# A change to a kernel

A Trainium2 kernel in raw Bass. Each change is traced through the code before it is run; then its result is given, and at the end why.

## The inputs

From the reference program:

~~~python
D_MODEL = 1024
BATCH = 1
SEQ = 256
DEPTH = 2
N_NSA_HEADS = 8
N_NSA_KV = 2
NSA_GROUP = N_NSA_HEADS // N_NSA_KV
N_SB_HEADS = 4
N_FOX_HEADS = 4
HEAD_DIM = D_MODEL // (N_NSA_HEADS + N_SB_HEADS + N_FOX_HEADS)
MIX_WIDTH = (N_NSA_HEADS + N_SB_HEADS + N_FOX_HEADS) * HEAD_DIM
ROPE_DIM = HEAD_DIM // 4
ROPE_THETA = 500000.0
CMP_BLOCK = 32
CMP_STRIDE = 16
CMP_HIDDEN = HEAD_DIM
SEL_BLOCK = 64
SEL_TOPK = 16
WINDOW = 512
Q_BLOCK = 128
SEL_Q_BLOCK = 32
MEM_LEN = 256
N_MEM_HEADS = 4
MEM_HEAD_DIM = 64
D_FF = 2816
CONV_WIDTH = 3
EPS = 1e-6
NSA_Q = N_NSA_HEADS * HEAD_DIM
NSA_KV = N_NSA_KV * HEAD_DIM
NSA_GATES = 3 * N_NSA_HEADS
SB_W = N_SB_HEADS * HEAD_DIM
FOX_W = N_FOX_HEADS * HEAD_DIM
IN_COLS = NSA_Q + 6 * NSA_KV + NSA_GATES + 3 * SB_W + 3 * FOX_W + N_FOX_HEADS
GRID_W = 64
CTX_LEN = 256
N_MIXERS = 2
RET_HEADS = 4
RET_QK_DIM = D_MODEL // RET_HEADS
RET_V_DIM = 2 * D_MODEL // RET_HEADS
RET_CHUNK = 128
DECAY_EXP_FWD = 5.0
DECAY_EXP_BWD = 5.5
def setup_inputs(seed=0):
    out = dict(first_inputs(seed))
    for name, value in second_inputs(seed + 1).items():
        if name != "x":
            out[name + "_2"] = value
    return out
def setup_inputs(seed=0):
    import zlib
    import numpy as np
    out = dict(_drawn_inputs(seed))
    spreads = {}
    factors = {'norm_mix': 3.144,
     'b_forget': 3.522,
     'cmp_pe_k': 8.0,
     'norm_cross': 8.0,
     'norm_mem': 8.0,
     'conv_b': 4.748,
     'norm_mix_2': 3.9,
     'norm_ffn_2': 6.535,
     'final_norm_2': 2.715}
    for name, (base, spread) in spreads.items():
        noise = np.random.default_rng([zlib.crc32(name.encode()), seed]).standard_normal(out[name].shape)
        drawn = base * np.exp(spread * noise) if base else spread * noise
        out[name] = __import__('jax').numpy.asarray(drawn.astype(out[name].dtype))
    for name, factor in factors.items():
        out[name] = (out[name] * factor).astype(out[name].dtype)
    return out
~~~

## The kernel

This version passes the check below. Parts that the changes do not touch are left out, as marked.

~~~python
import numpy as np
from contextlib import ExitStack
import concourse.bass as bass
from concourse import mybir
S = 256
D = 1024
KB = D // 128
DEPTH = 2
DH = 64
D_FF = 2816
FB = D_FF // 128
NC_BLK = 16
N_CMP = 15
CMP_L = 32
# ... lines 15 to 17 left out
PIECE = 1024
RING = 8
LAG = 5
RET_HEADS = 4
FIRST = ["qkv", "mkv", "out", "mq", "mo", "up", "down"]
ORDER = [8, 15, 9, 10, 0, 1, 2, 3, 16, 17, 4, 5, 11, 12, 18, 19, 6, 7, 13, 14, 20, 21]
MIX = len(ORDER) // 2
STAGES = [("qkv", 0, 2 * MIX, 0), ("mkv", 0, 4, 0), ("out", 0, 8, 0), ("mq", 0, 2, 0), ("mo", 0, 2, 1),
# ... lines 26 to 32 stand in the diff
def stage_table():
    table, r, p, j = [], 0, 0, 0
    for name, i, n, ada in STAGES:
# ... lines 36 to 41 left out
TABLE, N_STREAM = stage_table()
def next_piece(st, i, s):
    return i * st["per"] + (st["base"] + s * (st["per"] // 2))
def piece_place(st, i, s):
    if type(i) is int and i == 0:
        return st["r0"] + s
    return i * st["per"] + (st["base"] - st["per"] + s * (st["per"] // 2))
# ... lines 49 to 61 left out
V_PE = _take(DEPTH * 2 * CMP_L)
# ... lines 63 to 67 left out
V_FINAL1 = _take(KB)
NV = _v[0]
_v[0] = 0
C_ONES = _take(128)
C_EPS = _take(1)
C_ID = _take(128)
# ... lines 74 to 121 left out
    rot = -1.0 * (p == f + 64) + 1.0 * (p == f - 64)
# ... lines 123 to 129 left out
        own = np.where(i >= j, np.exp(np.maximum(i - j, 0) * lf), 0) + np.where(j >= i, np.exp(np.maximum(j - i, 0) * lb), 0)
# ... lines 131 to 135 left out
        self.eng, self.sem, self.n, self.i, self.per = eng, sem, 0, None, 0
    def value(self):
        return self.n if self.i is None else self.i * self.per + self.n
    def link(self, ins):
        ins.then_inc(self.sem, 1)
        self.n += 1
        self.eng.wait_ge(self.sem, self.value())
    def enter(self, i, per):
        self.i, self.per, self.n_in = i, per, self.n
# ... lines 145 to 147 left out
def transformer(nc, xT_d, memT_d, ctxT_d, cond_d, stream_d, vecs_d, const_d, rope1_d, rope2_d, decay_d,
# ... lines 149 to 152 left out
    with ctx:
        def sb(name, shape, dt=F32):
            return ctx.enter_context(nc.sbuf_tensor(name, shape, dt))
        def sem(name):
            return ctx.enter_context(nc.semaphore(name))
        ring = sb("ring", [128, RING, PIECE])
        WH = sb("WH", [128, 2, PIECE], F32R)
        WL = sb("WL", [128, 2, PIECE], F32R)
        x = sb("x", [128, KB, S])
        AH = sb("AH", [128, KB, 2, S], F32R)
        AL = sb("AL", [128, KB, 2, S], F32R)
        scr = sb("scr", [128, 8, S])
        scr1, scr2 = scr[:, 0:4, :], scr[:, 4:8, :]
        rms = sb("rms", [128, S])
        rstd = sb("rstd", [128, S])
        rstd_m = sb("rstd_m", [128, S])
        vecs = sb("vecs", [128, NV])
# ... lines 170 to 193 left out
        cv = sb("cv", [128, 2, S])
        prod = sb("prod", [128, S])
        PcT = prod
# ... lines 197 to 203 stand in the diff
        def at(name, shape, kb, dt=F32):
            return nc.alloc_sbuf_tensor_at(name, shape, dt, offset=arena_at + kb * 1024)
        P = at("P", [128, 22, S], 0)
# ... lines 207 to 221 left out
        FH = at("FH", [128, FB, S], 0, F32R)
        FL = at("FL", [128, FB, S], 22, F32R)
# ... lines 224 to 232 stand in the diff
        og = ybuf
        accs = ctx.enter_context(nc.psum_tensor("accs", [128, 4, 512], F32))
        projs = ctx.enter_context(nc.psum_tensor("projs", [128, 2, 512], F32))
        acc = [accs[:, i, :] for i in range(4)]
        proj = [projs[:, i, :] for i in range(2)]
        ob = [ctx.enter_context(nc.psum_tensor(f"ob{i}", [128, 512], F32)) for i in range(2)]
        misc = ob[1]
        ident = const[:, C_ID:C_ID + 128]
        ones = const[:, C_ONES:C_ONES + 128]
        eps = const[:, C_EPS:C_EPS + 1]
        in_x, in_x2, in_mem, in_vec, in_ones, in_const, in_ctx = (
            sem(n) for n in ("in_x", "in_x2", "in_mem", "in_vec", "in_ones", "in_const", "in_ctx"))
        in_rope1, in_rope2, in_gw, in_w1v, in_w1k, in_w2 = (
            sem(n) for n in ("in_rope1", "in_rope2", "in_gw", "in_w1v", "in_w1k", "in_w2"))
        in_decay = [sem("in_decay0"), sem("in_decay1")]
        arrived = [sem(f"arrived{r}") for r in range(RING)]
        loaded = sem("loaded")
        consumed = sem("consumed")
        wh_ready = sem("wh_ready")
        mm_done = sem("mm_done")
        bank_free = [sem("bank_free0"), sem("bank_free1")]
        sq_ready, sq_used, rms_ready = sem("sq_ready"), sem("sq_used"), sem("rms_ready")
        t_ready, nh_ready, nl_ready = sem("t_ready"), sem("nh_ready"), sem("nl_ready")
        x_ready = sem("x_ready")
        a_chain, v_chain, p_chain = sem("a_chain"), sem("v_chain"), sem("p_chain")
# ... lines 258 to 260 left out
        rope_mm, cos_done, rope_done = sem("rope_mm"), sem("cos_done"), sem("rope_done")
        turn_mm, turned = sem("turn_mm"), sem("turned")
        kb_ready, part_mm, part_ready, hid_mm, hid_ready, cmp_mm, kc_ready, vc_ready, zero_ready = (
            sem(n) for n in ("kb_ready", "part_mm", "part_ready", "hid_mm", "hid_ready", "cmp_mm", "kc_ready", "vc_ready", "zero_ready"))
        st_mm, st_ready, cs_mm, cs_ready, ce_ready, pc_ready, pct_mm, pct_ready = (
            sem(n) for n in ("st_mm", "st_ready", "cs_mm", "cs_ready", "ce_ready", "pc_ready", "pct_mm", "pct_ready"))
        sc_ready, max_ready, exp_ready, p_ready, t_mm, pt_ready, pv_done = (
            sem(n) for n in ("sc_ready", "max_ready", "exp_ready", "p_ready", "t_mm", "pt_ready", "pv_done"))
        ln_ready, sp_ready, cut_ready = (sem(n) for n in ("ln_ready", "sp_ready", "cut_ready"))
# ... lines 270 to 278 stand in the diff
        def units_first():
            out = [dict(kind="soft", b=j, q=j, k=8 + branch, v=2 * (branch - 1), gate=3 * j + branch, first=False)
# ... lines 281 to 299 left out
        def mod_of(layer, c):
            return mod[:, 48 * layer + KB * c:48 * layer + KB * c + KB]
        def is_first(step):
            return type(step) is int and step == 0
        def loop(eng, steps, step, chain=None, per=0, peel=False):
# ... lines 305 to 351 left out
        def _(act):
            A = nc.scalar.activation
            chain = Chain(act, a_chain)
            n = dict(norm=0, split=0, x=0, q=0, u=0, soft=0, stick=0, o=0, tap=0, pair=0, ret=0)
# ... lines 356 to 362 stand in the diff
                        if last and s == 1 and tail:
                            tail()
                        act.wait_ge(mm_done, i * 2 + (st["p0"] + s + 1))
# ... lines 366 to 375 left out
                if after:
                    for i in range(st["steps"]):
                        step(i, i + 1 == st["steps"])
# ... lines 379 to 385 stand in the diff
                A(FH[:, step, :], prod[:], ACT.Copy).then_inc(fh_ready, 1)
            def copy_to(dst, scale=1.0):
                def evac(i, s):
                    A(dst(i * 2 + s), proj[s][:, 0:S], ACT.Copy, scale=scale).then_inc(bank_free[s], 1)
                return evac
            def square(src, m, kb):
                if kb >= 4:
                    act.wait_ge(sq_used, 8 * m + kb - 3)
                A(scr1[:, kb % 4, :], src[:, kb, :], ACT.Square).then_inc(sq_ready, 1)
            def squares(blocks):
                def go():
                    act.preload_act_table(ACT.Sqrt)
                    for kb in range(KB):
                        x_is(n["x"] + kb // blocks + 1)
                        square(x, n["norm"], kb)
                return go
            def root():
                act.wait_ge(sq_used, 8 * n["norm"] + 8)
                A(rms[:], misc[:, 0:S], ACT.Sqrt, bias=eps, scale=1.0 / D).then_inc(rms_ready, 1)
                n["norm"] += 1
            def high(m, kb, shift=None, sel=0):
                act.wait_ge(t_ready, 8 * m + kb + 1)
                A(AH[:, kb, sel, :], scr2[:, kb % 4, :], ACT.Identity,
                  bias=0.0 if shift is None else shift[:, kb:kb + 1]).then_inc(nh_ready, 1)
# ... lines 410 to 426 left out
            def x_is(count):
                act.wait_ge(x_ready, count)
# ... lines 429 to 474 left out
            for i in range(DEPTH):
# ... lines 476 to 491 left out
                def turned_out(t, dst, bank):
                    act.wait_ge(turn_mm, 4 * i + t + 1)
                    A(dst, bank.rearrange("p (a n) -> p a n", a=4), ACT.Copy).then_inc(turned, 1)
# ... lines 495 to 567 left out
                if i == DEPTH - 1:
                    act.wait_ge(nl_ready, 8 * n["split"])
                    act.dma_start(ctxT[:], ctxT_d).then_inc(in_ctx, 16)
                attend(units_first())
                weights(k0 + 2, tail=squares(2))
                n["x"] += 4
# ... lines 574 to 579 stand in the diff
                def up(step, s):
                    if s == 0:
# ... lines 582 to 601 left out
            K = DEPTH * len(FIRST)
            def second_ffn(k, layer, first):
                norm(x, shift=mod_of(layer, 3), squared=True)
                q = n["q"] + 1
                def swiglu(step, s):
                    if s == 0:
                        A(cv[:, 0, :], proj[0][:, 0:S], ACT.Silu).then_inc(bank_free[0], 1)
                    else:
                        act.wait_ge(bank_free[1], step + (q + 1))
                        A(FH[:, step, :], prod[:], ACT.Copy).then_inc(fh_ready, 1)
                act.preload_act_table(ACT.Silu)
# ... lines 613 to 655 stand in the diff
            norm(x, shift=mod_of(1, 0), squared=True)
            q = n["q"]
            def conv_in(i, s):
                if s == 0:
                    act.wait_ge(bank_free[1], i + (q + 1))
# ... lines 661 to 664 left out
            def conv_gate(i, s):
                A(cv[:, s, :], CU[:, i * 2 + s, 1:S + 1], ACT.Copy,
                  scale=vecs[:, bass.ds(i * 2 + (V_CW2 + KB + s), 1)]).then_inc(tap_ready, 1)
# ... lines 668 to 676 left out
        def _(dve):
# ... lines 678 to 680 left out
            def split(r, p, s):
                dve.wait_ge(wh_ready, p + 1)
                V.tensor_tensor(WL[:, s, :], ring[:, r % RING, :], WH[:, s, :].bitcast(F32), ALU.subtract).then_inc(consumed, 1)
# ... lines 684 to 752 left out
            def lower(step, count):
                dve.wait_ge(fh_ready, count)
                V.tensor_tensor(FL[:, step, :], prod[:], FH[:, step, :].bitcast(F32), ALU.subtract).then_inc(fl2_ready, 1)
            def root(dst=None):
                dve.wait_ge(rms_ready, n["norm"] + 1)
                chain.link(V.reciprocal((dst or rstd)[:], rms[:]))
                n["norm"] += 1
            def scaled(m, src, gain, kb, by):
                if kb >= 4:
                    dve.wait_ge(nl_ready, 8 * m + kb - 3)
                V.scalar_tensor_tensor(out=scr2[:, kb % 4, :], in0=src[:, kb, :], scalar=gain[:, kb:kb + 1], in1=by[:],
                                       op0=ALU.mult, op1=ALU.mult).then_inc(t_ready, 1)
            def low(m, kb, sel=0, shift=None):
                dve.wait_ge(nh_ready, 8 * m + kb + 1)
                hi = AH[:, kb, sel, :].bitcast(F32)
                if shift is None:
                    V.tensor_tensor(AL[:, kb, sel, :], scr2[:, kb % 4, :], hi, ALU.subtract).then_inc(nl_ready, 1)
                else:
                    V.scalar_tensor_tensor(out=AL[:, kb, sel, :], in0=scr2[:, kb % 4, :], scalar=shift[:, kb:kb + 1],
                                           in1=hi, op0=ALU.add, op1=ALU.subtract).then_inc(nl_ready, 1)
# ... lines 773 to 840 left out
            for i in range(DEPTH):
# ... lines 842 to 851 left out
                def sine(part, b0, nb):
                    dve.wait_ge(rope_mm, 4 * i + part + 1)
                    chain.link(V.tensor_tensor(cv[:, 0:nb, :], accs[:, part, 0:nb * S].rearrange("p (a n) -> p a n", a=nb),
                                               rope1[:, 1, :].unsqueeze(1).to_broadcast([128, nb, S]), ALU.mult))
                def turned_by(part, b0, nb):
                    dve.wait_ge(cos_done, 4 * i + part + 1)
                    V.tensor_tensor(P[:, b0:b0 + nb, :], P[:, b0:b0 + nb, :], cv[:, 0:nb, :], ALU.add).then_inc(rope_done, 1)
                    dve.wait_ge(rope_done, 4 * i + part + 1)
# ... lines 860 to 959 left out
                n["tap"] += 2 * FB
                n["pair"] += FB
# ... lines 962 to 970 stand in the diff
            def modulations(layer):
                biased(48 * layer, 48 * layer + (40 if layer == 0 else 48))
                dve.sem_inc(mod_ready, 1)
                scales = [(2 * layer, mod_of(layer, 1), V_MIX2 + KB * layer), (2 * layer + 1, mod_of(layer, 4), V_FFN2 + KB * layer)]
                if layer == 0:
                    scales.append((4, modc[:, 8:16], V_MIX2))
                for c, scale, gain in scales:
# ... lines 978 to 983 stand in the diff
                gated = n["gated"]
                def product(step, s):
                    if s == 0:
                        return
                    dve.wait_ge(bank_free[0], step + (q + 1))
                    dve.wait_ge(fl2_ready, step + gated)
                    V.tensor_tensor(prod[:], cv[:, 0, :], proj[1][:, 0:S], ALU.mult).then_inc(bank_free[1], 1)
                def swiglu(step, s):
                    if s == 1:
                        lower(step, step + (gated + 1))
# ... lines 994 to 1065 stand in the diff
            q = n["q"]
            def conv_in(i, s):
                if s == 1:
                    dve.wait_ge(bank_free[0], i + (q + 2))
                    V.tensor_tensor(CU[:, i, 1:S + 1], cv[:, 0, :], proj[1][:, 0:S], ALU.mult).then_inc(bank_free[1], 1)
# ... lines 1071 to 1090 left out
        def _(pool):
# ... lines 1092 to 1099 left out
            for i in range(DEPTH):
# ... lines 1101 to 1128 left out
                for v, un in enumerate(units_first()):
                    if un["kind"] == "stick":
                        u = u0 + v
                        stick += 1
                        pool.wait_ge(sp_ready, stick)
                        d = scr[:, 4 * (u % 2):4 * (u % 2) + 4, 0:128]
# ... lines 1135 to 1141 stand in the diff
                    pool.wait_ge(rope_mm, 4 * DEPTH + rot + 1)
                    G.tensor_tensor(what[:, 2 * h:2 * h + 2, 0:S], what[:, 2 * h:2 * h + 2, 0:S],
                                    rope2[:, 128:128 + 2 * S].rearrange("p (a n) -> p a n", a=2), ALU.mult).then_inc(cos_done, 1)
# ... lines 1145 to 1151 left out
        def _(pe):
            T = nc.tensor
            n = dict(norm=0, split=0, q=0, u=0, soft=0, o=0, bank=0)
            def mm(out, lhsT, rhs, start, stop):
                return T.matmul(out, lhsT, rhs, start=start, stop=stop, skip_group_check=True)
            def turn_over(count, bank=ob[0]):
                for _ in range(count):
                    mm(bank[:], still[:, 0:128], still[:], True, True)
            def upper(s, t):
# ... lines 1161 to 1169 stand in the diff
                    sum_squares(kb)
                turn_over(14)
                n["norm"] += 1
            def make(k, hi, lo, w=S, fresh=False, after=None):
                st = TABLE[k]
                q = n["q"] + 1
                normed = 8 * (n["split"] - 1)
# ... lines 1177 to 1208 left out
                if after:
                    for i in range(st["steps"]):
                        if i >= alone:
                            step(i)
                        after(i)
                elif st["steps"] > alone:
# ... lines 1215 to 1221 stand in the diff
                def step(i, first):
                    for s in range(2):
                        pe.wait_ge(wh_ready, i * 2 + (st["p0"] + s + 1))
                        for t in range(8):
                            mm(half(t), upper(s, t), hi(i, s), first and s == 0 and t % 2 == 0, False)
                            mm(half(t), upper(s, t), lo(i, s), False, False)
                        pe.wait_ge(consumed, piece_place(st, i, s) + 1)
                        for t in range(8):
                            ins = mm(half(t), lower(s, t), hi(i, s), False, False)
                        ins.then_inc(mm_done, 1)
# ... lines 1232 to 1252 left out
                    last_step(0, True)
                else:
# ... lines 1255 to 1261 stand in the diff
                pe.wait_ge(fl2_ready, done + 2)
                add(k, lambda s0, s: FH[:, s0 * 2 + s, :], lambda s0, s: FL[:, s0 * 2 + s, :],
                    after_first=lambda: pe.wait_ge(fl2_ready, done + blocks))
# ... lines 1265 to 1359 left out
            for i in range(DEPTH):
# ... lines 1361 to 1363 left out
                def rotated(blocks, part):
                    for c, blk in enumerate(blocks):
                        ins = mm(accs[:, part, c * S:c * S + S], const[:, C_ROT:C_ROT + 128], P[:, blk, :], True, True)
                    ins.then_inc(rope_mm, 1)
# ... lines 1368 to 1475 left out
                add(k0 + 2, lambda s0, s: AH[:, s0 * 2 + s, 0, :], lambda s0, s: AL[:, s0 * 2 + s, 0, :],
                    after_first=lambda: pe.wait_ge(ol_ready, n["o"]))
# ... lines 1478 to 1488 left out
            K = DEPTH * len(FIRST)
            def second_ffn(k, gated):
# ... lines 1491 to 1587 stand in the diff
            make(K + 7, X(AH), X(AL), fresh=True)
            make(K + 8, X(AH), X(AL))
# ... lines 1590 to 1593 left out
    kb, nb = w.shape[0] // 128, w.shape[1] // 128
# ... lines 1595 to 1601 left out
def layout(inp):
    a = {k: np.asarray(v) for k, v in inp.items()}
    heads = np.arange(8).reshape(2, 4).T.reshape(-1)
# ... lines 1605 to 1609 left out
    pieces = {}
    for i in range(DEPTH):
# ... lines 1612 to 1621 left out
        pieces["down", i] = inputs_first(a["w_down"][i])
        pieces["ada", i] = a["ada_w_2"][i].T.reshape(N_MOD, 128, PIECE)
# ... lines 1624 to 1630 stand in the diff
    pieces["cb", 1] = c[0:8]
    pieces["co", 1] = inputs_first(a["conv_w_out_2"][0])
    stream = np.empty((N_STREAM, 128, PIECE), np.float32)
    ada = np.concatenate([pieces["ada", i] for i in range(DEPTH)])
    for at, (name, i, n, per_step) in enumerate(STAGES):
        assert len(pieces[name, i]) == n, (name, len(pieces[name, i]), n)
        st, w = TABLE[at], pieces[name, i]
        stream[st["r0"]], stream[st["r0"] + 1] = w[0], w[1]
        for step in range(st["steps"]):
            last = step == st["steps"] - 1
# ... lines 1641 to 1645 left out
    for at, name in ((V_MIX, "norm_mix"), (V_CROSS, "norm_cross"), (V_MEM, "norm_mem"), (V_FFN, "norm_ffn"),
                     (V_CW, "conv_w"), (V_CB, "conv_b"), (V_ADAB, "ada_b_2"),
                     (V_MIX2, "norm_mix_2"), (V_FFN2, "norm_ffn_2"), (V_CW2, "conv_w_2")):
# ... lines 1649 to 1676 left out
~~~

## The check

Each version is built for the chip and then run in the instruction-level simulator with its race detector on. The run must end, and the outputs must be finite and agree with the reference within bounds. A version can fail by a data race, a semaphore race, a deadlock, NaN or inf, wrong values, a read of memory that it has not written, or a refusal by the build. The simulator fills memory that was never written with NaN and refuses most reads of bytes that still belong to an earlier tile. The race detector takes semaphore waits and drains, with what follows from them, as order. Queue order serves between TensorE's matmuls and transposes, except in the row-tile case below; on another engine it does not order a compute instruction's write after an earlier compute instruction's read, whatever the distance. It also counts as data races, when nothing orders them, two engines on one PSUM bank and 32-partition quadrant, reads included; two matmuls from different row tiles of one tiling mode into one bank and quadrant; and two Pool instructions in which different Q7 cores both read or both write the same 16 partitions, the cores being counted from each operand's start partition. A wait on an engine's compute instruction covers its earlier compute instructions. Most reads of SBUF or PSUM bytes last written under another tensor's name are refused, padding included.

## Change 1, to the kernel above

~~~diff
--- before.py
+++ after.py
@@ -26,7 +26,7 @@
           ("up", 0, 2 * FB, 0), ("down", 0, FB, 1),
           ("qkv", 1, 2 * MIX, 1), ("mkv", 1, 4, 0), ("out", 1, 8, 0), ("mq", 1, 2, 0), ("mo", 1, 2, 0),
           ("up", 1, 2 * FB, 0), ("down", 1, FB, 2),
-          ("rq", 0, 8, 0), ("rg", 0, 16, 2), ("rk", 0, 8, 2), ("rv", 0, 16, 0), ("ro", 0, 16, 2),
+          ("rq", 0, 8, 0), ("rg", 0, 16, 0), ("rk", 0, 8, 2), ("rv", 0, 16, 2), ("ro", 0, 16, 2),
           ("f13", 0, 2 * FB, 0), ("f2", 0, FB, 1),
           ("cx", 1, 16, 0), ("cb", 1, 8, 0), ("co", 1, 8, 0), ("f13", 1, 2 * FB, 0), ("f2", 1, FB, 0)]
 N_MOD = 48
@@ -197,7 +197,7 @@
         crow = sb("crow", [128, PIECE])
         mod = sb("mod", [128, DEPTH * 48])
         modc = sb("modc", [128, 2 * KB])
-        gs = sb("gs", [128, 5, KB])
+        gs = sb("gs", [128, 6, KB])
         ARENA = 80 * 1024
         arena_at = nc.sbuf_base
         sb("arena", [128, ARENA // 4])
@@ -224,9 +224,12 @@
         Q2 = at("Q2", [128, 8, S], 0)
         G2 = at("G2", [128, 16, S], 8)
         K2 = at("K2", [128, 8, 2 * S], 24)
-        V2 = at("V2", [128, 4, 2048], 40)
+        W2 = at("W2", [128, RET_HEADS, 4, S], 24)
+        V2 = at("V2", [128, 2, 4, 512], 40)
+        GL = at("GL", [128, 16, S], 8, F32R)
+        GH = at("GH", [128, 16, S], 56, F32R)
         D2 = at("D2", [128, 2, 4 * S], 72)
-        rope2 = at("rope2", [128, 128 + 4 * S], 72)
+        rope2 = at("rope2", [128, 128 + 4 * S], 56)
         ctxT = at("ctxT", [128, KB, S], 48)
         CU = at("CU", [128, KB, S + 2], 48)
         ybuf = at("ybuf", [128, KB, S], 48)
@@ -270,9 +273,10 @@
         oh_ready, ol_ready = sem("oh_ready"), sem("ol_ready")
         tap_ready, silu_ready, prod_ready, fh_ready, fl2_ready = (
             sem(n) for n in ("tap_ready", "silu_ready", "prod_ready", "fh_ready", "fl2_ready"))
-        in_cond, mod_ready, ret_sc, ret_w, ret_o, ret_sq, ret_ms, ret_rms, ret_t, ret_h, ret_l = (
-            sem(n) for n in ("in_cond", "mod_ready", "ret_sc", "ret_w", "ret_o", "ret_sq", "ret_ms", "ret_rms", "ret_t", "ret_h", "ret_l"))
-        y_ready, out_done, turned_v = sem("y_ready"), sem("out_done"), sem("turned_v")
+        in_cond, mod_ready, ret_sc, ret_w, ret_o, ret_g, ret_sq, ret_ms, ret_rms, ret_t, ret_h, ret_l = (
+            sem(n) for n in ("in_cond", "mod_ready", "ret_sc", "ret_w", "ret_o", "ret_g", "ret_sq", "ret_ms", "ret_rms", "ret_t", "ret_h", "ret_l"))
+        y_ready, out_done, ret_v = sem("y_ready"), sem("out_done"), sem("ret_v")
+        both_ready = sem("both_ready")
         bank_done = sem("bank_done")
         still_ready = sem("still_ready")
         block = ctx.enter_context(nc.Block())
@@ -356,7 +360,7 @@
             def split(r, s):
                 act.wait_ge(loaded, r + 1)
                 A(WH[:, s, :], ring[:, r % RING, :], ACT.Copy).then_inc(wh_ready, 1)
-            def weights(k, evac=None, per=0, peel=False, before=None, tail=None, after=None, evac_first=False):
+            def weights(k, evac=None, per=0, peel=False, before=None, tail=None, after=None, evac_first=False, banks=True):
                 st = TABLE[k]
                 def step(i, last):
                     for s in range(2):
@@ -379,7 +383,7 @@
                         after(i)
                 else:
                     loop(act, st["steps"], step, chain, per, peel)
-                if evac:
+                if evac and banks:
                     n["q"] += st["steps"]
             def upper(step, count):
                 act.wait_ge(prod_ready, count)
@@ -574,6 +578,10 @@
                 norm(x, squared=True)
                 weights(k0 + 3, copy_to(lambda j: mq[:, j, :], 64 ** -0.5), evac_first=True)
                 attend(units_memory())
+                if i == DEPTH - 1:
+                    act.dma_start(rope2[:], rope2_d).then_inc(in_rope2, 16)
+                    for h in range(2):
+                        act.dma_start(D2[:, h, :], decay_d[h]).then_inc(in_decay[h], 16)
                 weights(k0 + 4, tail=squares(2))
                 n["x"] += 4
                 norm(x, squared=True)
@@ -613,43 +621,69 @@
                 weights(k, swiglu)
                 weights(k + 1, tail=squares(1))
                 n["x"] += 8
-            norm(x, squared=True, final=True)
+            def gained_square(kb):
+                act.wait_ge(sq_used, 8 * n["norm"] + kb + 5)
+                A(scr1[:, kb % 4, :], x[:, kb, :], ACT.Square, scale=vecs[:, V_FINAL1 + kb:V_FINAL1 + kb + 1]).then_inc(sq_ready, 1)
+            for kb in range(4):
+                gained_square(kb)
+            act.wait_ge(sq_used, 8 * n["norm"] + 8)
+            A(rms[:], misc[:, 0:S], ACT.Sqrt, bias=eps, scale=1.0 / D).then_inc(rms_ready, 1)
+            for kb in range(4, KB):
+                gained_square(kb)
+            n["norm"] += 1
+            act.wait_ge(both_ready, 1)
+            A(rms[:], prod[:], ACT.Sqrt, bias=eps, scale=1.0 / D).then_inc(rms_ready, 1)
+            n["norm"] += 1
+            act.wait_ge(mod_ready, 1)
+            for kb in range(KB):
+                high(n["split"], kb, shift=mod_of(0, 0))
+            n["split"] += 1
             n["x"] += 8
-            act.wait_ge(mm_done, TABLE[K]["p0"])
-            act.dma_start(rope2[:], rope2_d).then_inc(in_rope2, 16)
-            x_is(n["x"])
-            act.wait_ge(in_ctx, 16)
-            act.wait_ge(mod_ready, 1)
-            norm(x, shift=mod_of(0, 0), ahead=ctxT)
-            norm(ctxT, shift=modc[:, 0:8], sel=1, squared=True)
-            weights(K, copy_to(lambda j: Q2[:, j, :]))
+            def context(step):
+                if step in (0, 1):
+                    act.wait_ge(in_ctx, 16)
+                    for kb in range(4 * step, 4 * step + 4):
+                        square(ctxT, n["norm"], kb)
+                if step == 3:
+                    root()
+                if step in (5, 7):
+                    for kb in range(2 * step - 10, 2 * step - 6):
+                        high(n["split"], kb, shift=modc[:, 0:8], sel=1)
+            weights(K, copy_to(lambda j: Q2[:, j, :]), after=context)
             def gate(i, s):
                 A(G2[:, i * 2 + s, :], proj[s][:, 0:S], ACT.Silu).then_inc(bank_free[s], 1)
             act.preload_act_table(ACT.Silu)
-            weights(K + 1, gate)
+            weights(K + 1, gate, after=lambda step: context(4 + step))
+            n["split"] += 1
             def keys(i, s):
                 A(K2[:, i * 2 + s, :], proj[s][:], ACT.Copy, scale=256 ** -0.5).then_inc(bank_free[s], 1)
             weights(K + 2, keys)
-            def values(i, s):
-                act.wait_ge(turn_mm, i * 2 + (4 * DEPTH + s - 1))
-                A(scr1[:, 2 * s:2 * s + 2, :].rearrange("p a n -> p (a n)"), proj[s][:], ACT.Copy).then_inc(bank_free[s], 1)
-            weights(K + 3, values)
-            act.wait_ge(rope_done, 4 * DEPTH + 8)
-            act.dma_start(D2[:, 0, :], decay_d[0]).then_inc(in_decay[0], 16)
-            for h in range(RET_HEADS):
-                if h + 1 < RET_HEADS:
-                    if h:
-                        act.wait_ge(ret_w, 2 * h)
+            def ret_squares(h):
+                act.wait_ge(ret_o, h + 1)
+                for b in range(2):
+                    A(scr2[:, 2 * b:2 * b + 2, :].rearrange("p a n -> p (a n)"), ob[b][:], ACT.Square).then_inc(ret_sq, 1)
+            def ret_root(h):
+                act.wait_ge(ret_ms, h + 1)
+                A(rms[:], proj[0][:, 0:S], ACT.Sqrt, bias=eps, scale=1.0 / 512).then_inc(ret_rms, 1)
+            def ret_high(h):
+                act.wait_ge(ret_t, h + 1)
+                A(GH[:, 4 * h:4 * h + 4, :], G2[:, 4 * h:4 * h + 4, :], ACT.Copy).then_inc(ret_h, 1)
+            def heads(i, s):
+                h, part = divmod(2 * i + s, 4)
+                if part == 3:
+                    for t in range(2):
+                        A(V2[:, h % 2, t, :], acc[t], ACT.Copy).then_inc(ret_v, 1)
+                    ret_squares(h)
+                if part == 0 and h:
+                    ret_root(h - 1)
+                if part == 1 and h:
+                    ret_high(h - 1)
+                if part == 2 and h in (1, 2):
+                    act.wait_ge(ret_w, 2 * h)
                     act.dma_start(D2[:, (h + 1) % 2, :], decay_d[h + 1]).then_inc(in_decay[(h + 1) % 2], 16)
-                o = ob if h % 2 == 0 else proj
-                for b in range(2):
-                    act.wait_ge(ret_o, h + 1)
-                    A(scr2[:, 2 * b:2 * b + 2, :].rearrange("p a n -> p (a n)"), o[b][:], ACT.Square).then_inc(ret_sq, 1)
-                act.wait_ge(ret_ms, h + 1)
-                A(rms[:], acc[2][:, 0:S], ACT.Sqrt, bias=eps, scale=1.0 / 512).then_inc(ret_rms, 1)
-                act.wait_ge(ret_t, h + 1)
-                A(AH[:, 2 * h:2 * h + 2, :, :].rearrange("p a b n -> p (a b) n"), G2[:, 4 * h:4 * h + 4, :], ACT.Copy).then_inc(ret_h, 1)
-            weights(K + 4, tail=squares(1))
+            weights(K + 3, heads, after=lambda step: None, banks=False)
+            ret_root(RET_HEADS - 1)
+            weights(K + 4, tail=squares(1), after=lambda step: ret_high(RET_HEADS - 1) if step == 0 else None)
             n["x"] += 8
             second_ffn(K + 5, 0, True)
             act.wait_ge(mod_ready, 2)
@@ -962,9 +996,6 @@
                 n["gated"] += FB
                 weights(k0 + 6, into_x=True)
             K = DEPTH * len(FIRST)
-            norm(x, vecs[:, V_FINAL1:V_FINAL1 + KB], final=(x, x_ready))
-            n["x"] += KB
-            dve.wait_ge(x_ready, n["x"])
             chain.link(V.tensor_tensor(modc[:], modc[:], vecs[:, V_ADAB:V_ADAB + 16], ALU.add))
             def biased(j0, j1):
                 chain.link(V.tensor_tensor(mod[:, j0:j1], mod[:, j0:j1], vecs[:, V_ADAB + j0:V_ADAB + j1], ALU.add))
@@ -978,6 +1009,19 @@
                     chain.link(V.scalar_tensor_tensor(out=gs[:, c, :], in0=scale, scalar=1.0, in1=vecs[:, gain:gain + KB],
                                                       op0=ALU.add, op1=ALU.mult))
             modulations(0)
+            chain.link(V.tensor_tensor(gs[:, 5, :], gs[:, 0, :], vecs[:, V_FINAL1:V_FINAL1 + KB], ALU.mult))
+            root()
+            chain.link(V.tensor_tensor(rstd_m[:], rstd[:], rstd[:], ALU.mult))
+            dve.wait_ge(sq_used, 8 * n["norm"] + 8)
+            V.tensor_tensor(prod[:], ob[0][:, 0:S], rstd_m[:], ALU.mult).then_inc(both_ready, 1)
+            root(rstd_m)
+            chain.link(V.tensor_tensor(rstd_m[:], rstd_m[:], rstd[:], ALU.mult))
+            for kb in range(KB):
+                scaled(n["split"], x, gs[:, 5, :], kb, rstd_m)
+                if kb:
+                    low(n["split"], kb - 1, shift=mod_of(0, 0))
+            low(n["split"], KB - 1, shift=mod_of(0, 0))
+            n["split"] += 1
             def second_ffn(k, layer):
                 norm(x, gs[:, 1 + 2 * layer, :], shift=mod_of(layer, 3))
                 q = n["q"] + 1
@@ -994,72 +1038,91 @@
                 weights(k, swiglu, before=product)
                 n["gated"] += FB
                 weights(k + 1, gate=mod_of(layer, 5), into_x=True)
-            norm(x, gs[:, 0, :], shift=mod_of(0, 0))
-            dve.wait_ge(in_ctx, 16)
-            norm(ctxT, gs[:, 4, :], sel=1, shift=modc[:, 0:8])
-            weights(K)
-            weights(K + 1)
-            weights(K + 2)
+            def sine(rot):
+                dve.wait_ge(rope_mm, 4 * DEPTH + rot + 1)
+                bank = proj[0] if rot == 7 else acc[2 + rot % 2]
+                chain.link(V.tensor_tensor(cv[:], bank.rearrange("p (a n) -> p a n", a=2),
+                                           rope2[:, 128 + 2 * S:128 + 4 * S].rearrange("p (a n) -> p a n", a=2), ALU.mult))
+            def turned_by(rot):
+                what, h = (Q2, K2)[rot // 4], rot % 4
+                dve.wait_ge(cos_done, 4 * DEPTH + rot + 1)
+                V.tensor_tensor(what[:, 2 * h:2 * h + 2, 0:S], what[:, 2 * h:2 * h + 2, 0:S], cv[:], ALU.add).then_inc(rope_done, 1)
+                dve.wait_ge(rope_done, 4 * DEPTH + rot + 1)
+            def context(step):
+                if step == 0:
+                    dve.wait_ge(in_rope2, 16)
+                    for kb in range(KB):
+                        V.scalar_tensor_tensor(out=x[:, kb, :], in0=x[:, kb, :], scalar=vecs[:, V_FINAL1 + kb:V_FINAL1 + kb + 1], in1=rstd[:],
+                                               op0=ALU.mult, op1=ALU.mult).then_inc(x_ready, 1)
+                    n["x"] += KB
+                if 2 <= step <= 5:
+                    turned_by(step - 2)
+                if 1 <= step <= 4:
+                    sine(step - 1)
+                if step == 3:
+                    root(rstd_m)
+                    dve.wait_ge(in_ctx, 16)
+                if step in (6, 8):
+                    for kb in range(2 * step - 12, 2 * step - 8):
+                        low(n["split"], kb, sel=1, shift=modc[:, 0:8])
+                if step in (4, 6):
+                    for kb in range(2 * step - 8, 2 * step - 4):
+                        scaled(n["split"], ctxT, gs[:, 4, :], kb, rstd_m)
+            weights(K, after=context)
+            weights(K + 1, after=lambda step: context(4 + step))
+            n["split"] += 1
+            def keys(step):
+                if step >= 2:
+                    turned_by(step + 2)
+                if step >= 1:
+                    sine(step + 3)
+            weights(K + 2, after=keys)
             n["q"] += 4 + 8 + 4
-            st = TABLE[K + 3]
-            def turned_out(i, s, m):
-                dve.wait_ge(turn_mm, m)
-                V.tensor_copy(V2[:, :, bass.ds(i * 256 + s * 128, 128)], acc[s][:].rearrange("p (a n) -> p a n", a=4)).then_inc(turned_v, 1)
-            def rv_step(i, last):
-                for s in range(2):
-                    if not last:
-                        split(i * 2 + (st["r0"] + 2 + s), i * 2 + (st["p0"] + 2 + s), s)
-                    else:
-                        split(TABLE[K + 4]["r0"] + s, TABLE[K + 4]["p0"] + s, s)
-                    turned_out(i - 1, s, i * 2 + (4 * DEPTH + s - 1))
-            for s in range(2):
-                split(st["r0"] + 2 + s, st["p0"] + 2 + s, s)
-            dve.wait_ge(in_rope2, 16)
-            with dve.Fori(1, 7) as i:
-                rv_step(i, False)
-            rv_step(7, True)
-            for s in range(2):
-                turned_out(7, s, 4 * DEPTH + 14 + s + 1)
-            n["q"] += 8
-            rot = 0
-            for what in (Q2, K2):
-                for h in range(RET_HEADS):
-                    dve.wait_ge(rope_mm, 4 * DEPTH + rot + 1)
-                    sc = scr2[:, 2 * (rot % 2):2 * (rot % 2) + 2, :]
-                    chain.link(V.tensor_tensor(sc, acc[2 + rot % 2][:].rearrange("p (a n) -> p a n", a=2),
-                                               rope2[:, 128 + 2 * S:128 + 4 * S].rearrange("p (a n) -> p a n", a=2), ALU.mult))
-                    dve.wait_ge(cos_done, 4 * DEPTH + rot + 1)
-                    V.tensor_tensor(what[:, 2 * h:2 * h + 2, 0:S], what[:, 2 * h:2 * h + 2, 0:S], sc, ALU.add).then_inc(rope_done, 1)
-                    dve.wait_ge(rope_done, 4 * DEPTH + rot + 1)
-                    rot += 1
             def decayed(h):
                 dve.wait_ge(ret_sc, h + 1)
                 dve.wait_ge(in_decay[h % 2], 16 * (h // 2 + 1))
-                if h:
-                    dve.wait_ge(ret_o, h)
                 for b in range(2):
-                    V.tensor_tensor(scr1[:, 2 * b:2 * b + 2, :].rearrange("p a n -> p (a n)"), acc[b][:],
+                    V.tensor_tensor(W2[:, h, 2 * b:2 * b + 2, :].rearrange("p a n -> p (a n)"), proj[b],
                                     D2[:, h % 2, 512 * b:512 * b + 512], ALU.mult).then_inc(ret_w, 1)
-            decayed(0)
-            for h in range(RET_HEADS):
-                o = ob if h % 2 == 0 else proj
+            def gated(h):
                 dve.wait_ge(ret_sq, 2 * h + 2)
                 for b in range(2):
                     g2 = G2[:, 4 * h + 2 * b:4 * h + 2 * b + 2, :]
-                    chain.link(V.tensor_tensor(g2, g2, o[b][:].rearrange("p (a n) -> p a n", a=2), ALU.mult))
-                if h + 1 < RET_HEADS:
-                    decayed(h + 1)
+                    chain.link(V.tensor_tensor(g2, g2, ob[b][:].rearrange("p (a n) -> p a n", a=2), ALU.mult))
+                dve.sem_inc(ret_g, 1)
+            def normed(h):
                 dve.wait_ge(ret_rms, h + 1)
                 chain.link(V.reciprocal(rstd[:], rms[:]))
                 g4 = G2[:, 4 * h:4 * h + 4, :]
                 V.tensor_tensor(g4, g4, rstd[:].unsqueeze(1).to_broadcast([128, 4, S]), ALU.mult).then_inc(ret_t, 1)
+            def ret_low(h):
                 dve.wait_ge(ret_h, h + 1)
-                hi = AH[:, 2 * h:2 * h + 2, :, :].rearrange("p a b n -> p (a b) n")
-                V.tensor_tensor(AL[:, 2 * h:2 * h + 2, :, :].rearrange("p a b n -> p (a b) n"), g4, hi.bitcast(F32),
+                V.tensor_tensor(GL[:, 4 * h:4 * h + 4, :], G2[:, 4 * h:4 * h + 4, :], GH[:, 4 * h:4 * h + 4, :].bitcast(F32),
                                 ALU.subtract).then_inc(ret_l, 1)
-            dve.wait_ge(ret_l, RET_HEADS)
+            def heads(i, s):
+                h, part = divmod(2 * i + s, 4)
+                if h == 0:
+                    if part == 0:
+                        turned_by(6)
+                        sine(7)
+                    if part == 1:
+                        turned_by(7)
+                    if part == 2:
+                        decayed(0)
+                if part == 3:
+                    for t in range(2, 4):
+                        V.tensor_copy(V2[:, h % 2, t, :], acc[t]).then_inc(ret_v, 1)
+                    if h + 1 < RET_HEADS:
+                        decayed(h + 1)
+                    gated(h)
+                if part == 0 and h:
+                    normed(h - 1)
+                if part == 1 and h:
+                    ret_low(h - 1)
+            weights(K + 3, heads, after=lambda step: None)
+            normed(RET_HEADS - 1)
             biased(40, 48)
-            weights(K + 4, gate=mod_of(0, 2), into_x=True)
+            weights(K + 4, gate=mod_of(0, 2), into_x=True, after=lambda step: ret_low(RET_HEADS - 1) if step == 1 else None)
             second_ffn(K + 5, 0)
             modulations(1)
             norm(x, gs[:, 2, :], shift=mod_of(1, 0))
@@ -1135,7 +1198,6 @@
                         G.affine_select(out=d, in_=d, pattern=[[0, 4], [1, 128]], compare_op=ALU.is_gt, fill=0.0,
                                         base=0, channel_multiplier=-1).then_inc(cut_ready, 1)
             pool.wait_ge(in_rope2, 16)
-            pool.wait_ge(in_ctx, 16)
             rot = 0
             for what in (Q2, K2):
                 for h in range(RET_HEADS):
@@ -1161,9 +1223,9 @@
                 return WH[:, s, 128 * t:128 * t + 128]
             def lower(s, t):
                 return WL[:, s, 128 * t:128 * t + 128]
-            def sum_squares(kb):
+            def sum_squares(kb, bank=misc):
                 pe.wait_ge(sq_ready, 8 * n["norm"] + kb + 1)
-                mm(misc[:, 0:S], ones, scr1[:, kb % 4, :], kb == 0, kb == KB - 1).then_inc(sq_used, 1)
+                mm(bank[:, 0:S], ones, scr1[:, kb % 4, :], kb == 0, kb == KB - 1).then_inc(sq_used, 1)
             def norm(split=True):
                 n["split"] += split
                 for kb in range(KB):
@@ -1215,7 +1277,7 @@
                     with pe.Fori(alone, st["steps"]) as i:
                         step(i)
                 n["q"] += st["steps"]
-            def add(k, hi, lo, after_first=None):
+            def add(k, hi, lo, after_first=None, until=None):
                 st = TABLE[k]
                 def half(t):
                     return acc[t // 2][:, t % 2 * S:t % 2 * S + S]
@@ -1255,7 +1317,13 @@
                     step(0, True)
                     if after_first:
                         after_first()
-                    with pe.Fori(1, st["steps"] - 1) as i:
+                    first = 1
+                    if until:
+                        with pe.Fori(1, until[0]) as i:
+                            step(i, False)
+                        first = until[0]
+                        until[1]()
+                    with pe.Fori(first, st["steps"] - 1) as i:
                         step(i, False)
                     last_step(st["steps"] - 1, False)
             def add_gated(k, done, blocks):
@@ -1491,97 +1559,96 @@
                 norm()
                 make(k, X(AH), X(AL), fresh=True)
                 add_gated(k + 1, gated - FB, FB)
-            norm(False)
-            norm()
-            norm()
-            make(K, X(AH), X(AL), fresh=True)
-            make(K + 1, X(AH), X(AL))
-            make(K + 2, XM(AH), XM(AL), 2 * S)
-            def turn_values(s, m):
-                if m is not None:
-                    pe.wait_ge(turned_v, m)
-                for c in range(4):
-                    src = scr1[:, 2 * s + c // 2, 128 * (c % 2):128 * (c % 2) + 128]
-                    ins = T.transpose(acc[s][:, 128 * c:128 * c + 128], src, ident)
-                ins.then_inc(turn_mm, 1)
+            for bank in (misc, ob[0]):
+                for kb in range(KB):
+                    sum_squares(kb, bank)
+                n["norm"] += 1
+            n["split"] += 1
+            turn_over(18, acc[3])
+            def rotated(rot):
+                what, h = (Q2, K2)[rot // 4], rot % 4
+                if rot >= 2:
+                    pe.wait_ge(rope_done, 4 * DEPTH + rot - 1)
+                bank = proj[0] if rot == 7 else acc[2 + rot % 2]
+                for c in range(2):
+                    ins = mm(bank[:, c * S:c * S + S], rope2[:, 0:128], what[:, 2 * h + c, 0:S], True, True)
+                ins.then_inc(rope_mm, 1)
+            def context(step):
+                if step in (1, 2):
+                    for kb in range(4 * step - 4, 4 * step):
+                        sum_squares(kb)
+                if step == 2:
+                    n["norm"] += 1
+                if step == 1:
+                    pe.wait_ge(in_rope2, 16)
+                if 1 <= step <= 4:
+                    rotated(step - 1)
+            make(K, X(AH), X(AL), fresh=True, after=context)
+            make(K + 1, X(AH), X(AL), after=lambda step: context(4 + step))
+            n["split"] += 1
+            pe.wait_ge(nl_ready, 8 * n["split"])
+            make(K + 2, XM(AH), XM(AL), 2 * S, after=lambda step: rotated(step + 3) if step else None)
+            def ret_scores(h):
+                if h == 0:
+                    pe.wait_ge(rope_done, 4 * DEPTH + 8)
+                if h >= 2:
+                    pe.wait_ge(ret_rms, h - 1)
+                for jt in range(4):
+                    for c in range(2):
+                        ins = mm(proj[jt // 2][:, jt % 2 * S:jt % 2 * S + S], K2[:, 2 * h + c, 128 * jt:128 * jt + 128], Q2[:, 2 * h + c, :],
+                                 c == 0 and jt % 2 == 0, c == 1)
+                ins.then_inc(ret_sc, 1)
+            def ret_out(h):
+                pe.wait_ge(ret_w, 2 * h + 2)
+                pe.wait_ge(ret_v, 4 * h + 4)
+                if h:
+                    pe.wait_ge(ret_g, h)
+                for b in range(4):
+                    for jt in range(4):
+                        ins = mm(ob[b // 2][:, b % 2 * S:b % 2 * S + S], V2[:, h % 2, jt, 128 * b:128 * b + 128],
+                                 W2[:, h, jt, :], b % 2 == 0 and jt == 0, jt == 3)
+                ins.then_inc(ret_o, 1)
+            def ret_norm(h):
+                pe.wait_ge(ret_w, 2 * min(h + 1, RET_HEADS - 1) + 2)
+                for b in range(4):
+                    pe.wait_ge(ret_sq, 2 * h + b // 2 + 1)
+                    ins = mm(proj[0][:, 0:S], ones, scr2[:, b, :], b == 0, b == 3)
+                ins.then_inc(ret_ms, 1)
             st = TABLE[K + 3]
-            q = n["q"] + 1
-            def values_step(i, first):
-                for s in range(2):
-                    pe.wait_ge(wh_ready, i * 2 + (st["p0"] + s + 1))
-                    pe.wait_ge(bank_free[s], i + q)
-                    for kb in range(KB):
-                        mm(proj[s][:], upper(s, kb), XM(AH)(kb), kb == 0, False)
-                        mm(proj[s][:], upper(s, kb), XM(AL)(kb), False, False)
-                    pe.wait_ge(consumed, piece_place(st, i, s) + 1)
-                    for kb in range(KB):
-                        ins = mm(proj[s][:], lower(s, kb), XM(AH)(kb), False, kb == KB - 1)
-                    ins.then_inc(mm_done, 1)
-                    if not first:
-                        turn_values(s, None)
-            values_step(0, True)
-            values_step(1, False)
-            with pe.Fori(2, 8) as i:
-                for s in range(2):
-                    pe.wait_ge(wh_ready, i * 2 + (st["p0"] + s + 1))
-                    pe.wait_ge(bank_free[s], i + q)
-                    for kb in range(KB):
-                        mm(proj[s][:], upper(s, kb), XM(AH)(kb), kb == 0, False)
-                        mm(proj[s][:], upper(s, kb), XM(AL)(kb), False, False)
-                    pe.wait_ge(consumed, piece_place(st, i, s) + 1)
-                    for kb in range(KB):
-                        ins = mm(proj[s][:], lower(s, kb), XM(AH)(kb), False, kb == KB - 1)
-                    ins.then_inc(mm_done, 1)
-                    turn_values(s, i * 2 + (s - 3))
-            n["q"] += 8
             for s in range(2):
                 pe.wait_ge(bank_free[s], n["q"] + 1)
-                turn_values(s, 13 + s)
-            pe.wait_ge(in_rope2, 16)
-            rot = 0
-            for what in (Q2, K2):
-                for h in range(RET_HEADS):
-                    if rot >= 2:
-                        pe.wait_ge(rope_done, 4 * DEPTH + rot - 1)
-                    for c in range(2):
-                        ins = mm(acc[2 + rot % 2][:, c * S:c * S + S], rope2[:, 0:128], what[:, 2 * h + c, 0:S], True, True)
-                    ins.then_inc(rope_mm, 1)
-                    rot += 1
-            pe.wait_ge(rope_done, 4 * DEPTH + 8)
-            pe.wait_ge(turned_v, 16)
-            def ret_scores(h):
-                if h:
-                    pe.wait_ge(ret_w, 2 * h)
-                for jt in range(4):
-                    for c in range(2):
-                        ins = mm(acc[jt // 2][:, jt % 2 * S:jt % 2 * S + S], K2[:, 2 * h + c, 128 * jt:128 * jt + 128], Q2[:, 2 * h + c, :],
-                                 c == 0 and jt % 2 == 0, c == 1)
-                ins.then_inc(ret_sc, 1)
-            def ret_norm(h):
-                for b in range(4):
-                    pe.wait_ge(ret_sq, 2 * h + b // 2 + 1)
-                    if h and b == 0:
-                        pe.wait_ge(ret_rms, h)
-                    ins = mm(acc[2][:, 0:S], ones, scr2[:, b, :], b == 0, b == 3)
-                ins.then_inc(ret_ms, 1)
-            ret_scores(0)
-            for h in range(RET_HEADS):
-                o = ob if h % 2 == 0 else proj
-                if h >= 2:
-                    pe.wait_ge(ret_t, h - 1)
-                pe.wait_ge(ret_w, 2 * h + 2)
-                for b in range(4):
-                    for jt in range(4):
-                        ins = mm(o[b // 2][:, b % 2 * S:b % 2 * S + S], V2[:, jt, 512 * h + 128 * b:512 * h + 128 * b + 128],
-                                 scr1[:, jt, :], b % 2 == 0 and jt == 0, jt == 3)
-                ins.then_inc(ret_o, 1)
-                if h + 1 < RET_HEADS:
-                    ret_scores(h + 1)
-                ret_norm(h)
-            pe.wait_ge(ret_rms, RET_HEADS)
+            for p in range(16):
+                h, part = divmod(p, 4)
+                s = p % 2
+                pe.wait_ge(wh_ready, st["p0"] + p + 1)
+                if part == 0 and h:
+                    pe.wait_ge(ret_v, 4 * h)
+                for c in range(2):
+                    for t in range(4):
+                        own = slice(128 * (t % 2), 128 * (t % 2) + 128)
+                        rows = WH[:, s, 512 * c:512 * c + 512]
+                        mm(acc[t], AH[:, 2 * part + c, t // 2, own], rows, part == 0 and c == 0, False)
+                        mm(acc[t], AL[:, 2 * part + c, t // 2, own], rows, False, False)
+                pe.wait_ge(consumed, piece_place(st, p // 2, s) + 1)
+                for c in range(2):
+                    for t in range(4):
+                        own = slice(128 * (t % 2), 128 * (t % 2) + 128)
+                        ins = mm(acc[t], AH[:, 2 * part + c, t // 2, own], WL[:, s, 512 * c:512 * c + 512], False, part == 3 and c == 1)
+                ins.then_inc(mm_done, 1)
+                if p == 0:
+                    rotated(7)
+                if p == 2:
+                    ret_scores(0)
+                if part == 0 and h:
+                    ret_norm(h - 1)
+                if part == 3:
+                    if h + 1 < RET_HEADS:
+                        ret_scores(h + 1)
+                    ret_out(h)
+            ret_norm(RET_HEADS - 1)
             pe.wait_ge(ret_l, RET_HEADS - 1)
-            add(K + 4, lambda s0, s: AH[:, s0, s, :], lambda s0, s: AL[:, s0, s, :],
-                after_first=lambda: pe.wait_ge(ret_l, RET_HEADS))
+            add(K + 4, lambda s0, s: GH[:, s0 * 2 + s, :], lambda s0, s: GL[:, s0 * 2 + s, :],
+                until=(6, lambda: pe.wait_ge(ret_l, RET_HEADS)))
             G0 = FB * DEPTH
             second_ffn(K + 5, G0 + FB)
             norm()
@@ -1624,7 +1691,9 @@
         pieces["f13", i] = np.stack([outputs_first(a["ffn_w1_2"][i]), outputs_first(a["ffn_w3_2"][i])], 1).reshape(2 * FB, 128, PIECE)
         pieces["f2", i] = inputs_first(a["ffn_w2_2"][i])
     r = outputs_first(a["ret_w_qkvg_2"][0])
-    pieces["rq", 0], pieces["rk", 0], pieces["rv", 0], pieces["rg", 0] = r[0:8], r[8:16], r[16:32], r[32:48]
+    pieces["rq", 0], pieces["rk", 0], pieces["rg", 0] = r[0:8], r[8:16], r[32:48]
+    v = a["ret_w_qkvg_2"][0][:, 2 * D:4 * D].reshape(4, 2, 128, RET_HEADS, 512)
+    pieces["rv", 0] = v.transpose(3, 0, 2, 1, 4).reshape(16, 128, PIECE)
     pieces["ro", 0] = inputs_first(a["ret_w_o_2"][0])
     c = outputs_first(a["conv_w_in_2"][0])
     pieces["cx", 1] = np.stack([c[8:16], c[16:24]], 1).reshape(16, 128, PIECE)
~~~

### Trace

1. The hunks, in order.
   - STAGES: `rg` goes from 2 ada pieces per step to 0, and `rv` from 0 to 2.
   - `gs` grows to 6 rows (32 bytes more per partition).
   - Arena: new W2 (24–40 KiB), smaller V2 (40–56), GL (8–24), GH (56–72); rope2 moves from 72 to 56.
   - Semaphores: `ret_g`, `ret_v`, `both_ready` are new; `turned_v` goes.
   - ACT: `weights(..., banks=True)`; early rope2 and D2 loads; a merged final and mixing norm; context, heads and gate hooks.
   - DVE: the merged norm, `sine`/`turned_by` hooks using `cv`, and the `heads` work.
   - Pool: the `in_ctx` wait is removed.
   - PE: a `bank` argument, `until` in `add`, rotations interleaved into `make`, and values computed directly into acc[0..3].
   - Host: `rv` pieces are laid out per head.

2. Ada total. Steps are n/2. mo0 gives 1, down0 11, qkv1 11, down1 22, so 45 before `rq`. Then rk 8, rv 16, ro 16 and f2 11 make 96 = 2·48, as before. `modulations(0)` needs 40 and has 45. `biased(40, 48)` follows rk, where the count is at least 53. Closed.

3. Arena. rope2 takes (128+1024)·4 = 4608 bytes, 56–60.5 KiB. GH head 0 takes 56–60 KiB, and ACT writes it after `ret_t` 1, which DVE raises after `turned_by(7)`, which follows the last users of rope2. W2 head h and K2 head h share 24+4h to 28+4h. `decayed(h)` waits `ret_sc` h+1, so K2's last read is past. GL lies on G2 at the same elements: `ret_low` reads `G2[:, 4 * h:4 * h + 4, :]` and writes GL at those addresses, after ACT's read under `ret_h`. V2 slot 1 (48–56) lies on ctxT, whose last reader is `scaled` in step 6. Who held 56–80 when rope2 and D2 are loaded early is in lines left out.

4. Merged norm. With m the norm count, squares use sq_ready 8m+1..8m+8. `gained_square(kb)` waits sq_used 8m+kb+5: for kb=0 that is the matmul of block 4 in the same slot; for kb=4 it is 8m+9, gained block 0. PE sends these to misc (ob[1]) and then to ob[0]. Could ACT overwrite `rms` before DVE's reciprocal? It waits `both_ready`, which DVE raises after the linked reciprocal. `root(rstd_m)` overwrites rstd_m after rms_ready, which follows the product that read it. Algebra: the second mean square is the sum of (x·final)² times rstd², and `gs[:, 5, :]` holds final times gs0. Closed.

5. x is rescaled in place by `context(0)`. Its earlier readers were ACT's squares (covered by rms_ready) and `scaled`, whose last t_ready precedes the nh_ready that the last `low` waits on. Ordered.

6. Rotations during K and K+1. PE `rotated(0..3)` runs at steps 1 to 4, with banks `acc[2 + rot % 2]`. For rot=2, acc[2] is rewritten after `rope_done, 4 * DEPTH + 1`, that is after `turned_by(0)`, which follows the linked `sine(0)`. rot=3 likewise. At rot=4, the first of K+2, the wait is count 3: `turned_by(2)`. Closed while each reuse is by another rotation.

7. Rotations in K+2 (four steps). PE issues rot 4, 5, 6 after steps 1, 2, 3. DVE's `keys` runs `sine(4)` at step 1, `turned_by(4)` and `sine(5)` at step 2, `turned_by(5)` and `sine(6)` at step 3. So rotation 6 is the last matmul group into acc[2] in K+2, raising `rope_mm` to 4·DEPTH+7, and DVE's `sine(6)` waits for that and reads acc[2].

8. What holds PE before the next write of acc[2]? After `rotated(6)` come `pe.wait_ge(bank_free[s], n["q"] + 1)` for s=0,1, then for p=0 `pe.wait_ge(wh_ready, st["p0"] + p + 1)`. The `ret_v` wait needs `part == 0 and h`, so it does not apply at h=0. Then `mm(acc[t], AH[...], rows, part == 0 and c == 0, False)` runs t=0..3 with start set, so t=2 overwrites acc[2] while `sine(6)` may not have read it.

9. Does any of those waits carry `sine(6)`? bank_free in K+2 is raised by ACT's `keys` evacuation, a copy of proj. wh_ready is raised by ACT's `split`, which waits `loaded`; for p=0 that split belongs to K+2's last step and needs nothing after rotation 6. Wherever DVE's hook stands inside its step, `sine(6)` comes after rotation 6 through rope_mm, and neither ACT signal comes after `sine(6)`.

10. Could `consumed` order it? `pe.wait_ge(consumed, piece_place(st, p // 2, s) + 1)` stands below the upper-half loop, so acc[2] has already been written. `rotated(7)` waits rope_done 4·DEPTH+6 only after p=0, and that covers `turned_by(5)`, not `sine(6)`. `rotated(6)` waited for count 5 only. The lines of `make` left out precede `after(i)`; after the loop only `n["q"] += st["steps"]` follows. Nothing orders the pair.

11. Timing agrees. In K+2's last step DVE has splits of 1024 columns, two ada pieces, `turned_by(5)` and its wait on Pool's product before `sine(6)`. PE needs only ACT's split and copies. The Trainium skill, on PSUM, states that engines must be guarded by bank and quadrant, and that a TensorE write against a VectorE read there is a collision, not a stall. Here both use all 128 partitions of acc[2].

12. acc[3]: `sine(5)` reads it, and p=0, t=3 overwrites it. rope_done 5 covers `turned_by(4)`, issued before `sine(5)`, so that wait does not show this pair ordered. It is not needed for the finding.

13. Remaining head loop. For h≥1, `ret_v` 4h joins two ACT and two DVE copies, and ACT cannot run a head ahead because PE needs all four, so that semaphore is clean. `ret_scores(0)` rewrites proj after rope_done 8, which covers `sine(7)`. `ret_scores(h)` for h≥2 waits `ret_rms` h-1, the read of proj[0] before it. `ret_out(h)` waits `ret_g` h before reusing ob. `ret_norm` writes proj[0] after ret_w of the next head, so that head's scores are already read. At p=0 proj is protected by the bank_free waits. No cycle appears.

14. Operand legality. `acc[t]` is 512 fp32, one bank. AH and WH are both F32R, V2 and W2 both F32. PSUM reads come from ACT and DVE with one PSUM input each; Pool touches only SBUF. The host's `rv` reshape gives 4·4 = 16 pieces of [128, 2·512], matching `rows`.

15. Weighing. The merged norm, the overlays and the head loop close where printed. The handover from rotation 6 to the values accumulation does not: DVE's read of acc[2] in `sine(6)` and PE's p=0 write have no path between them on any schedule. The race detector should report that PSUM conflict first; wrong K rotations would be the numerical symptom behind it. The forecast is a data race.

Verdict before the run: it fails with a data race (chance of passing: 8 in 100).

### Result

The version failed with a data race.

~~~text
PsumBankConflict: PSUM bank conflict (core 0): DVE READ(accs) and the earlier PE WRITE(accs) both use PSUM bank 2, partitions 0-31, and nothing orders them: the earlier instruction is PE instruction #6895 and engine DVE is only synchronized with PE instructions through #6872.
Prior Instruction I-10265 :  PE Matmult out=[dt.float32@accs_set+1024:[[2048, 128], [1, 512]]] in=[dt.float32r@WL_set+512:[[2048, 128], [1, 512]], dt.float32r@AH_set+768:[[4096, 128], [1, 128]]] start_tensor_calc=False stop_tensor_calc=False tile_size=(128, 128) tile_position=(0, 0) 
Current Instruction I-4194 : DVE TensorTensor wait:S[rope_mm]>=15 out=[dt.float32@cv_set:[[512, 128], [1, 512]]] in=[dt.float32@accs_set+1024:[[2048, 128], [1, 512]], dt.float32@rope2_74_set+640:[[1152, 128], [1, 512]]] op=AluOpType.mult  update:S[v_chain]++1
~~~

## Trying a fix

Steps 7 to 12 found it. DVE's read of `accs_set+1024`, bank 2, waiting `rope_mm` >= 15, is `sine(6)`; PE #6895 is a lower-half matmul of values on `acc[2]`, and DVE is synchronized only through #6872. This repair makes PE wait for `sine(6)` before p=0. `turned_by(6)` therefore moves into `keys`, since its present hook follows p=0. `ret_scores(1)` likewise misses `decayed(0)`'s proj reads; it gets a `ret_w` wait.

~~~diff
--- before.py
+++ after.py
@@ -1077,4 +1077,6 @@
                 if step >= 1:
                     sine(step + 3)
+                if step == 3:
+                    turned_by(6)
             weights(K + 2, after=keys)
             n["q"] += 4 + 8 + 4
@@ -1104,5 +1106,4 @@
                 if h == 0:
                     if part == 0:
-                        turned_by(6)
                         sine(7)
                     if part == 1:
@@ -1594,4 +1595,6 @@
                 if h >= 2:
                     pe.wait_ge(ret_rms, h - 1)
+                if h:
+                    pe.wait_ge(ret_w, 2 * h)
                 for jt in range(4):
                     for c in range(2):
@@ -1618,4 +1621,5 @@
             for s in range(2):
                 pe.wait_ge(bank_free[s], n["q"] + 1)
+            pe.wait_ge(rope_done, 4 * DEPTH + 7)
             for p in range(16):
                 h, part = divmod(p, 4)
~~~

`rope_done` 4·DEPTH+7 follows the linked reads in `sine(5)` and `sine(6)`, and `turned_by(6)` needs only rotation 6 and Pool's product, both available before p=0. Its counts keep their order. `ret_w` 2 needs only `ret_scores(0)`, so neither wait closes a cycle as far as printed lines show. The main risk is a further unordered pair or an arena overlap in the later phase, which the first failure hid. A pass is more likely than not. Chance of passing: 72 in 100.

The patched version passed the check.

The pass confirms that the patched version no longer leaves the reported pair unordered; it was not run on a chip. The patch cures the fault. It gives up the overlap of `turned_by(6)` with the values matmuls. No run tested the `ret_w` hunk alone, and its fault rests partly on where `weights`, left out, places `split`. That the former hook of `turned_by(6)` follows p=0 rests on the same left-out lines. The forecast's "`ret_w` 2 needs only `ret_scores(0)`" is false: `decayed(0)` also waits on `in_decay[0]`.

## Why change 1 failed

The deciding rule, in the message and the Trainium skill on PSUM, is that unordered engines may not share a bank and quadrant. Before the change the values matmuls went to `proj` and the rotations came after them; `rope_done, 4 * DEPTH + 8` then stood before the later `accs` writes. On a chip, overlapping accesses would collide with wrong data, and PE running ahead destroys the rotation.

The trace in hindsight. The forecast was right. Steps 7 to 10 decided it. The trace named the high half; the message names a later low-half write of the same p.

False: step 15, "the head loop close where printed". No printed wait orders `ret_scores(1)`, which rewrites `proj`, after `decayed(0)`'s read; that the split of piece p=3 comes before that read is likely, since its place is left out. Step 13 tested only h=0 and h≥2. This was not run alone; the patched version adds `pe.wait_ge(ret_w, 2 * h)`.

Step 12's `acc[3]` pair was not reported by a run. Step 9 rested partly on left-out `split` placement; the message settles it for `acc[2]`.

To carry over. When a matmul group is moved to start on banks that interleaved work used, check that its first write waits for the last reader of each bank, and check every trip of a guard such as `h == 0` and `h >= 2` for the one between.
